# A change to a kernel

A Trainium2 kernel in raw Bass for eight cores. Each change is traced through the code before it is run; then its result is given, and at the end why.

## The inputs

From the reference program:

~~~python
D_MODEL = 1024
BATCH = 4
SEQ = 4096
DEPTH = 2
DEC_BATCH = 32
DEC_SEQ = 32
PAST_LEN = 4096
CHUNK = 64
N_MIXERS = 2
N_ATTN_LAYERS = (DEPTH + 1) // 2
N_GMLP_LAYERS = DEPTH // 2
HEAD_DIM = 64
N_HEADS = D_MODEL // HEAD_DIM
N_KV_HEADS = 4
GQA_GROUP = N_HEADS // N_KV_HEADS
WINDOW = 128
WIN_CHUNKS = WINDOW // CHUNK
QKV_DIM = (N_HEADS + 2 * N_KV_HEADS) * HEAD_DIM
GMLP_CHUNK = 128
GMLP_HALF = 3 * D_MODEL
GMLP_GROUPS = 8
GMLP_GROUP_DIM = GMLP_HALF // GMLP_GROUPS
D_FF = 4 * D_MODEL
PLE_DIM = 256
EPS = 1e-6
NEG_INF = -1e30
kernel_name = 'hybrid_swa_sink_gmlp_stream_step'
def setup_inputs(seed: int = 0) -> dict:
    key = jax.random.key(seed)
    ks = jax.random.split(key, 24)
    f32 = jnp.float32
    nrm = lambda k, shape, scale: jax.random.normal(k, shape, f32) * scale
    win_rows = min(WINDOW, PAST_LEN)
    return {
        'x_prompt': nrm(ks[0], (BATCH, SEQ, D_MODEL), 1.0),
        'x_sample': nrm(ks[1], (DEC_BATCH, DEC_SEQ, D_MODEL), 1.0),
        'p_prompt': nrm(ks[2], (DEPTH, BATCH, SEQ, PLE_DIM), 1.0),
        'p_sample': nrm(ks[3], (DEPTH, DEC_BATCH, DEC_SEQ, PLE_DIM), 1.0),
        'cache_k': nrm(ks[4], (N_ATTN_LAYERS, DEC_BATCH, win_rows, N_KV_HEADS, HEAD_DIM), 1.0),
        'cache_v': nrm(ks[5], (N_ATTN_LAYERS, DEC_BATCH, win_rows, N_KV_HEADS, HEAD_DIM), 1.0),
        'g_mix': 1.0 + nrm(ks[6], (DEPTH, D_MODEL), 0.05),
        'g_ffn': 1.0 + nrm(ks[7], (DEPTH, D_MODEL), 0.05),
        'g_ple': 1.0 + nrm(ks[8], (DEPTH, D_MODEL), 0.05),
        'attn_w_qkv': nrm(ks[9], (N_ATTN_LAYERS, D_MODEL, QKV_DIM), D_MODEL ** -0.5),
        'attn_q_norm': 1.0 + nrm(ks[10], (N_ATTN_LAYERS, HEAD_DIM), 0.05),
        'attn_k_norm': 1.0 + nrm(ks[11], (N_ATTN_LAYERS, HEAD_DIM), 0.05),
        'attn_sinks': nrm(ks[12], (N_ATTN_LAYERS, N_HEADS), 1.0),
        'attn_w_o': nrm(ks[13], (N_ATTN_LAYERS, N_HEADS * HEAD_DIM, D_MODEL), (N_HEADS * HEAD_DIM) ** -0.5),
        'gmlp_w_uv': nrm(ks[14], (N_GMLP_LAYERS, D_MODEL, 2 * GMLP_HALF), D_MODEL ** -0.5),
        'gmlp_v_norm': 1.0 + nrm(ks[15], (N_GMLP_LAYERS, GMLP_HALF), 0.05),
        'gmlp_w_s': nrm(ks[16], (N_GMLP_LAYERS, GMLP_GROUPS, GMLP_CHUNK, GMLP_CHUNK), 0.5 * GMLP_CHUNK ** -0.5),
        'gmlp_b_s': 1.0 + nrm(ks[17], (N_GMLP_LAYERS, GMLP_GROUPS, GMLP_CHUNK), 0.02),
        'gmlp_w_out': nrm(ks[18], (N_GMLP_LAYERS, GMLP_HALF, D_MODEL), GMLP_HALF ** -0.5),
        'ffn_w1': nrm(ks[19], (DEPTH, D_MODEL, D_FF), D_MODEL ** -0.5),
        'ffn_w2': nrm(ks[20], (DEPTH, D_FF, D_MODEL), D_FF ** -0.5),
        'ple_w_proj': nrm(ks[21], (DEPTH, PLE_DIM, D_MODEL), PLE_DIM ** -0.5),
        'ple_w_gate': nrm(ks[22], (DEPTH, D_MODEL, D_MODEL), D_MODEL ** -0.5),
    }
~~~

## The kernel

This version passes the check below. Parts that the changes do not touch are left out, as marked.

~~~python
from contextlib import ExitStack
import numpy as np
import concourse.bass as bass
import concourse.mybir as mybir
from concourse.bass_utils import run_bass_kernel_spmd
F32 = mybir.dt.float32
BF16 = mybir.dt.bfloat16
AF = mybir.ActivationFunctionType
ALU = mybir.AluOpType
AX = mybir.AxisListType
EPS = 1e-6
N_HEADS = 16
SLOPES = [2.0 ** (-8.0 * (h + 1) / N_HEADS) for h in range(N_HEADS)]
NEG = -32768.0
NST = 2
TPS = 8
TP = TPS * 128
TMAX = TP + 128
NTOK = NST * TP + 128
NWB = 6
SLOT = 4096
AW = 73728 // 2
CN_G = 0
CN_QK = 48
CN_QS = 50
CN_SINK = 58
CN_VG = 74
CN_N = 98
GCOL = {"n0": 0, "nh": 0, "gn": 8, "fn0": 16, "fn1": 24, "pn0": 32, "pn1": 40}
def groups_of(st):
    return [(0, 512), (512, 512)] + ([(TP, 128)] if st == NST - 1 else [])
def tiles_of(t0, n):
    return range(t0 // 128, (t0 + n) // 128)
def by_chunk(ph, gi):
    return ph in ("gn", "n0", "nh")
def pooled(ph, gi):
    return ph == "nh" or ph == "n0" and gi != 0
def norm_tail(st, ph, gi, lag=0):
    out = [[] for _ in range(lag)] + [([] if by_chunk(ph, gi) else [("nm", st, ph, gi)]) + [("rs", st, ph, gi)]]
    if not ph.startswith("fn"):
        out += [[("ap", st, ph, gi, c), ("ap", st, ph, gi, c + 1)] for c in range(0, 8, 2)]
    return out
def unslot(slots):
    return [s for slot in slots for s in slot]
def pairwise(x, y):
    n = max(len(x), len(y))
    return [(x[i] if i < len(x) else []) + (y[i] if i < len(y) else []) for i in range(n)]
def merged(*parts):
    live = [[list(p), float(t), 0.0] for p, t in parts]
    out = []
    while live:
        s = min(live, key=lambda x: x[2] / x[1])
        if not s[0]:
            live.remove(s)
            continue
        steps, cost = s[0].pop(0)
        s[2] += cost
        out += steps
    return out
def flat(bundles):
    return [s for steps, _ in bundles for s in steps]
def small(gi):
    return gi in ("h", 2)
def head_job(kind, st, gi, c):
    return (kind, st, gi, c // 4 * 4 if small(gi) else c)
def qkv_bundles(st, gi, n, halo=False):
    out, wait = [], []
    if small(gi):
        jobs = [("kp", st, gi, 0)] + ([] if halo else [("qp", st, gi, 0), ("qp", st, gi, 4)])
        for j in jobs:
            out.append(([j + (0,)] + wait, 2048))
            out.append(([j + (1,)], 2048))
            wait = [("hb",) + j]
            if j[0] == "kp":
                out.append(([("vp", st, gi, 0 if halo else TPS)] + wait, 2048))
                wait = []
        return out + [([], 1024), (wait, 0)]
    lag = 2 if gi == 0 else 1
    for c in [("kp", st, gi, p) for p in range(2)]:
        out.append(([c + (0,), c + (1,)], 8 * n))
        wait.append(("hb",) + c)
    for t in tiles_of(*groups_of(st)[gi]):
        out.append(([("vp", st, gi, t)] + wait[:1], 8 * 256))
        wait = wait[1:]
    for q in [("qp", st, gi, c) for c in range(8)]:
        due = len(wait) - lag + 1
        out.append(([q + (0,)] + wait[:max(due, 0)] + [q + (1,)], 8 * n))
        wait = wait[max(due, 0):] + [("hb",) + q]
    out += [([w], 512) for w in wait]
    return out
def pooled_norm(st, ph, gi):
    out = [[("psq", st, ph, gi, c)] for c in range(2)]
    out += [[("nm", st, ph, gi, c)] + ([("psq", st, ph, gi, c + 2)] if c < 6 else []) for c in range(8)]
    return out + norm_tail(st, ph, gi)
def doubled(slots):
    return [slots[i] + (slots[i + 1] if i + 1 < len(slots) else []) for i in range(0, len(slots), 2)]
def threaded(bundles, slots, first):
    out = []
    for i, (steps, cost) in enumerate(bundles):
        j = i - first
        out.append((steps + (slots[j] if 0 <= j < len(slots) else []), cost))
    return out + [(x, 512) for x in slots[max(0, len(bundles) - first):]]
def attn_bundles(st, tiles):
    units = [(t, g) for t in tiles for g in range(4)]
    out = []
    for i in range(len(units) + 3):
        if i < len(units):
            for half in range(2):
                out.append(([("sc", st) + units[i] + (half,)], 1024))
        if 2 <= i < len(units) + 2:
            out.append(([("pv", st) + units[i - 2]], 1024))
        if i >= 3 and units[i - 3][1] == 3:
            out.append(([("tr", st, units[i - 3][0])], 1024))
    return out
def sample_bundles(st):
    out = []
    for g in range(4):
        out += [([("ss", st, g, kt)], 1024) for kt in range(2)]
        if g:
            out.append(([("spv", st, g - 1)], 1300))
    out += [([], 1024), ([("spv", st, 3)], 1300), ([], 1024), ([("tr", st, TPS)], 1024)]
    return out
def wo_bundles(st, gi, n, wait=()):
    out = []
    for dc in range(8):
        out.append(([("wo", st, gi, dc, 0)], 4 * max(n, 128)))
        steps = [("wo", st, gi, dc, 1), ("cp", st, "fn0", gi, dc), ("sq", st, "fn0", gi, dc)]
        if dc == 1:
            steps += wait
        out.append((steps, 4 * max(n, 128)))
    return out, unslot(norm_tail(st, "fn0", gi))
def blocks8(kind, st, tag, ph, ng):
    seq = [(dc, gi) for dc in range(6) for gi in range(ng)] + [(dc, gi) for gi in range(ng) for dc in (6, 7)]
    out, wait = [], []
    for dc, gi in seq:
        out.append((kind, st) + tag + (dc, gi))
        out += wait
        if kind == "wx":
            out.append(("cp", st, ph, gi, dc))
        out.append(("sq", st, ph, gi, dc))
        wait = unslot(norm_tail(st, ph, gi)) if dc == 7 and gi == 0 else []
    return out, [norm_tail(st, ph, gi, gi if ng == 3 else 1) for gi in range(1, ng)]
def ffn_steps(st, l, wait):
    ng = len(groups_of(st))
    out = []
    for f in range(32):
        for gi in range(ng):
            out.append(("w1", st, l, f, gi))
            out += wait.pop(0) if wait else []
    more, tails = blocks8("w2", st, (l,), "pn%d" % l, ng)
    return out + more, tails
def ple_bundles(st, l, gi, n, wait):
# ... lines 153 to 163 left out
    if l == 1:
        return out, []
    tail = norm_tail(st, "gn", gi)
    return out, [[("sq", st, "gn", gi, 7)], [("nm", st, "gn", gi, 6)], [("nm", st, "gn", gi, 7)] + tail[0]] + tail[1:]
def gate_bundles(st, l, tails):
    grp = groups_of(st)
    out, wait = [], tails[0]
    late = []
    if len(tails) > 1:
        wait, late = pairwise(wait, tails[1][:3]), tails[1][3:]
    for gi in range(len(grp)):
        bundles, wait = ple_bundles(st, l, gi, grp[gi][1], pairwise(wait, late) if gi == 1 else wait)
        out += [list(steps) for steps, _ in bundles]
    return out, wait
def rv_tiles(s):
    return [TPS] if s[2] == 2 else list(range(TPS))
def gmlp_steps(st, wait):
    grp = groups_of(st)
    ng = len(grp)
    out = []
    for gi in range(ng):
        for j in range(2):
            for t in tiles_of(*grp[gi]):
                out.append(("vv", st, gi, j, t))
                out += wait.pop(0) if wait else []
    order = [2, 0, 1] if ng == 3 else [0, 1]
    for j in range(2, 8):
        for gi in order:
            out += [("vv", st, gi, j, t) for t in tiles_of(*grp[gi])]
            if j == 7 and gi == 2:
                out.append(("rv", st, gi))
    queue = []
    for g in range(8):
        for j in range(3):
            for gi in range(ng):
                out.append(("uu", st, g, j, gi))
                if (g, j, gi) == (0, 0, 1):
                    out.append(("rv", st, 0))
                queue.append(("sp", st, g, j, gi))
                if len(queue) > 6:
                    out.append(queue.pop(0))
    out += queue
    more, tails = blocks8("wx", st, (), "fn1", ng)
    return out + more, unslot_pairs(tails)
def unslot_pairs(tails):
    wait = []
    for t in tails:
        wait = pairwise(wait, t)
    return wait
def stage_order(st):
    last = st == NST - 1
    grp = groups_of(st)
    ng = len(grp)
    out = [("begin", st)]
    if st == 0:
        out.append(("clear", 0))
        for c in range(8):
            out += [("sq", 0, "n0", 0, c), ("nm", 0, "n0", 0, c)]
        out += unslot(norm_tail(0, "n0", 0))
        out += flat(threaded(qkv_bundles(0, 0, 512), doubled(pooled_norm(0, "nh", "h")), 9))
        out += flat(qkv_bundles(0, "h", 128, halo=True))
        rest = [(slot, 1600) for slot in pooled_norm(0, "n0", 1)]
    else:
        qkv = threaded(qkv_bundles(st, 0, 512), doubled(pooled_norm(st, "n0", 2)), 0)
        out += flat(threaded(qkv, pooled_norm(st, "n0", 1), 4))
        rest = []
    rest += qkv_bundles(st, 1, 512)
    out += merged((attn_bundles(st, range(0, 4)), 58000), (rest, 74000 if st else 92000))
    wo, wait = wo_bundles(st, 0, 512)
    if last:
        wo = qkv_bundles(st, 2, 128) + wo
    out += merged((attn_bundles(st, range(4, 8)), 58000), (wo, 45000 if last else 33000))
    wo, wait = wo_bundles(st, 1, 512, wait)
    if not last:
        out.append(("halo", st))
        out += flat(wo)
    else:
        out += merged((sample_bundles(st), 18000), (wo, 33000))
        wo, wait = wo_bundles(st, 2, 128, wait)
        out += flat(wo)
    steps, tails = ffn_steps(st, 0, [[], wait])
    out += steps
    gates, wait = gate_bundles(st, 0, tails)
    out += unslot(gates)
    steps, wait = gmlp_steps(st, wait)
    out += steps
    steps, tails = ffn_steps(st, 1, wait)
    out += steps
    gates, _ = gate_bundles(st, 1, tails)
    if not last:
        gates[1].append(("clear", 1))
        for c in range(8):
            gates[3 + c].append(("sq", 1, "n0", 0, c))
            gates[5 + c].append(("nm", 1, "n0", 0, c))
        for i, slot in enumerate(norm_tail(1, "n0", 0)):
            gates[(12, 13, 14, 14, 15)[i]] += slot
    return out + unslot(gates)
ORDER = [s for st in range(NST) for s in stage_order(st)]
class Count:
    def __init__(self):
        self.n = 0
        self.at = {}
    def mark(self, key):
        self.n += 1
        self.at[key] = self.n
    def __getitem__(self, key):
        return self.at[key]
WBLOCKS = []
for _st in range(NST):
    WBLOCKS += [("wkv", _st), ("wq0", _st), ("wq1", _st), ("wo0", _st), ("wo1", _st)]
    for _l in range(2):
        if _l == 1:
            WBLOCKS += [("v%d" % j, _st) for j in range(8)]
            WBLOCKS += [("u%d" % j, _st) for j in range(8)]
            WBLOCKS += [("x%d" % j, _st) for j in range(8)]
        WBLOCKS += [("a%d%d" % (_l, j), _st) for j in range(8)]
        WBLOCKS += [("b%d%d" % (_l, j), _st) for j in range(8)]
        WBLOCKS += [("p%d" % _l, _st), ("g%d0" % _l, _st), ("g%d1" % _l, _st)]
WIDX = {b: i for i, b in enumerate(WBLOCKS)}
def weights_of(s):
    k, st = s[0], s[1]
    if k in ("kp", "vp"):
        return ["wkv"]
    if k == "qp":
        return ["wq%d" % (s[3] // 4)]
    if k == "wo":
        return ["wo%d" % (s[3] // 4)]
    if k == "w1":
        return ["a%d%d" % (s[2], s[3] // 4)]
    if k == "w2":
        return ["b%d%d" % (s[2], s[3])]
    if k == "pg":
        return ["p%d" % s[2], "g%d%d" % (s[2], s[4] // 4)]
    if k == "vv":
        return ["v%d" % s[3]]
    if k == "uu":
# ... lines 300 to 303 left out
BANK = {}
FULL = {}
STAT = Count()
SQ = Count()
RING = {}
RINGREL = {}
PSQ = Count()
PRING = {}
SU = Count()
ACCREL = {}
RS = Count()
AP = Count()
NA = Count()
RH = Count()
AD = Count()
ADREL = {}
HID = Count()
H = Count()
PU = {}
PUREL = {}
PR = Count()
US = Count()
SSQ = Count()
RVD = Count()
RVA = Count()
GN = Count()
VG = Count()
WLAST = {}
def tabulate():
    used = [0] * 8
    filled = [0] * 8
    ring = {}
    def take(key, banks, name=None):
        name = name or tuple(banks)
        i = ring.get(name, 0)
        ring[name] = i + 1
        b = banks[i % len(banks)]
        used[b] += 1
        BANK[key] = (b, used[b])
        if key[0] not in ("rs", "hb"):
            filled[b] += 1
            FULL[key] = filled[b]
    pool = None
    pu = 0
    holder = {}
    user = {}
    nring = 0
    for s in ORDER:
        k, st = s[0], s[1]
        if k == "begin":
            pool = [0, 1, 2]
        elif k == "sq":
            SQ.mark(s)
            region = (2 if s[3] == "h" else s[3], s[2].startswith("pn"))
            if by_chunk(*s[2:4]):
                nring += 1
                RING[s] = nring
                RINGREL[nring] = ("nm",) + s[1:]
            elif s[4] == 0:
                ACCREL[s] = user.get(region)
            else:
                SU.mark(s)
                nring += 1
                RING[s] = nring
                RINGREL[nring] = s if s[4] < 7 else ("nm",) + s[1:4]
            if s[4] == 7 and region[1] and not by_chunk(*s[2:4]):
                user[region] = s
        elif k == "psq":
            PSQ.mark(s)
            PRING[PSQ.n] = ("nm",) + s[1:]
        elif k == "cp":
            NA.mark(s)
        elif k == "nm":
            bank = 5 if s[2] == "nh" else 3 if s[2] == "fn0" else 3 + s[3]
            if s[:4] == ("nm", 0, "n0", 1):
                bank = 2
            if len(s) == 4 or s[4] == 0:
                take(("rs",) + s[1:4], [bank])
            STAT.mark(s)
        elif k == "rs":
            RS.mark(s)
        elif k == "ap":
            AP.mark(s)
            user[2 if s[3] == "h" else s[3], False] = s
        elif k in ("kp", "qp"):
            if s[4] == 0:
                take(s[:4], [0, 1, 2, 6, 7] if s[2] == 0 else [0, 1] if s[2] == 2 else pool)
            else:
                hb = ("hb",) + s[:4]
                SQ.mark(hb)
                nring += 1
                RING[hb] = nring
                RINGREL[nring] = hb
        elif k == "hb":
            take(s, [3])
            STAT.mark(s)
            RH.mark(s)
            AD.mark(s)
            ADREL[AD.n] = ("job", s[1:])
        elif k == "vp":
            take(s, [0, 1, 2, 6, 7] if s[2] == 0 else [0, 1] if s[2] == 2 else pool)
        elif k == "sc":
            take(s, [4, 5] if s[2] < 4 else [4, 5, 2])
            PU[s] = (pu // 2 % 4, pu % 2)
            PUREL[s] = holder.get(PU[s])
            holder[PU[s]] = ("pv",) + s[1:4]
            pu += 1
        elif k in ("pv", "spv"):
            take(s, [6, 7])
        elif k == "tr":
            take(s, [6, 7])
        elif k == "ss":
            take(s, [4, 5, 2])
            if s[3]:
                PU[s] = (s[2], 0)
                PUREL[s] = holder.get(PU[s])
            else:
                PUREL[s] = ("spv", st, s[2] - 2) if s[2] >= 2 else None
        elif k == "wo":
            if s[4] == 0:
                take(s[:4], [0, 1])
        elif k == "w1":
            pool = [0, 1, 2, 6, 7]
            take(s, pool)
            AD.mark(s)
            HID.mark(s)
            ADREL[AD.n] = ("hid", s)
        elif k == "w2":
            take(s, pool)
            H.mark(s)
            user[s[4], False] = s
        elif k == "pg":
            take(s + ("p",), pool)
            take(s + ("g",), pool)
            AD.mark(s)
            H.mark(s)
            ADREL[AD.n] = ("h", s)
        elif k == "vv":
            take(s, pool)
            SSQ.mark(s)
        elif k == "rv":
# ... lines 445 to 452 left out
        elif k == "uu":
            take(s, pool)
            US.mark(s)
        elif k == "sp":
            take(s, pool)
            PR.mark(s)
        elif k == "wx":
            take(s, pool)
        job = {"pg": s + ("g",)}.get(k, s[:4] if k in ("kp", "qp", "wo") else s)
        for name in weights_of(s):
            WLAST[name, st] = job
tabulate()
UKEY = {n: s[1:] for s, n in US.at.items()}
def build_program():
    nc = bass.Bass("TRN2", target_bir_lowering=False)
    def din(name, shape):
        return nc.dram_tensor(name, list(shape), F32, kind="ExternalInput").ap()
    def dout(name, shape):
        return nc.dram_tensor(name, list(shape), F32, kind="ExternalOutput").ap()
    xT = din("xT", [128, 8, NTOK])
    xhT = din("xhT", [128, 8, 128])
    pTd = din("pTd", [2, 128, 2, NTOK])
    ckz = din("ckz", [128, 4, 4, 128])
# ... lines 476 to 502 left out
    def sem(name):
        return es.enter_context(nc.semaphore(name))
    def sb(name, shape, dt):
        return es.enter_context(nc.sbuf_tensor(name, list(shape), dt))
# ... lines 507 to 514 left out
    bias4 = sb("bias4", [128, 6, 128], BF16)
# ... lines 516 to 532 left out
    pb = [es.enter_context(nc.psum_tensor(f"pb{i}", [128, 512], F32)) for i in range(8)]
    def carve(lo, shape, dt):
# ... lines 535 to 538 left out
        else:
            ap = arena[:, lo // 2:lo // 2 + n]
            assert lo + 2 * n <= 2 * AW
        if len(shape) == 2:
            ap = ap.rearrange("p (a b) -> p a b", a=shape[0])
        elif len(shape) == 3:
            ap = ap.rearrange("p (a b c) -> p a b c", a=shape[0], b=shape[1])
        return ap
# ... lines 547 to 552 left out
    hTh = carve(46720, [8, 128], F32)
# ... lines 554 to 562 left out
    SLB = 9 * 384 * 2
# ... lines 564 to 596 left out
    kvi = sem("kv_cleared")
    wl = [sem(f"w_loaded{i}") for i in range(NWB)]
    xl = [[sem(f"x_loaded{gi}_{c}") for c in range(8)] for gi in range(3)]
    ys = [[sem(f"y_stored{gi}_{c}") for c in range(8)] for gi in range(2)]
    ys2 = sem("y_stored2")
    xpl = [sem(f"xp_loaded{c}") for c in range(8)]
    cnl = sem("cn_loaded")
    hhl = sem("halo_x_loaded")
    bl = sem("bias_loaded")
    pl = sem("p_loaded")
    wsl = sem("spatial_loaded")
# ... lines 608 to 611 left out
    N_INI = 9
    def span_all(st):
        return TP + (128 if st == NST - 1 else 0)
    P_LOADS = {(0, 0): 16, (0, 1): 32, (1, 0): 48, (1, 1): 64}
    def xcount(st, gi):
        return 16 * (st + 1) if gi < 2 else 16
    def wslot(name, st):
        i = WIDX[name, st]
        return i % NWB, 16 * (i // NWB + 1)
    def wview(name, st, a, b):
        return wring[WIDX[name, st] % NWB][:, 0:a * b].rearrange("p (c f) -> p c f", c=a)
    def hview(s, c):
        _, st, ph, gi = s[:4]
        t0, n = (0, 128) if gi == "h" else groups_of(st)[gi]
        if ph == "nh":
            return hTh[:, c, :]
        if ph == "n0" and st == 1 and gi == 0:
            return xp[:, c, :]
        return hT[:, c, t0:t0 + n]
    def rsview(ph, gi, t0, n):
        return rs_t[:, TP:TP + 128] if ph == "nh" else rs_t[:, t0:t0 + n]
    def accview(st, ph, gi):
        if ph.startswith("pn"):
            return adr[gi][:] if gi < 2 else acc2
        t0, n = (TP, 128) if gi == "h" else groups_of(st)[gi]
        return rs_t[:, t0:t0 + n]
    def span(st, gi):
        return (0, 128) if gi == "h" else groups_of(st)[gi]
    def kjob(st, t, g):
        if t < 0:
            return head_job("kp", 0, "h", g // 2)
        return head_job("kp", st, gi_of(st, t), g // 2)
    def vjob(st, t):
        if t < 0:
            return ("vp", 0, "h", 0)
        return ("vp", st, next(i for i, x in enumerate(groups_of(st)) if t in tiles_of(*x)), t)
    def head_cols(job):
        kind, st, gi, _ = job
        return (256 if kind == "kp" else 512) if small(gi) else span(st, gi)[1]
    def gi_of(st, t):
        return next(i for i, x in enumerate(groups_of(st)) if t in tiles_of(*x))
    def kv_of(st, t, g):
        if t < 0:
            return khal[:, g, :], vhal[:, g, :]
        return kz[:, g, t * 128:(t + 1) * 128], va[:, t, g, :]
    def pe_program():
        pe = nc.tensor
        seen = set()
        def first(key):
            new = key not in seen
            seen.add(key)
            return new
        def weights(name, st, a, b):
            if first((name, st)):
                slot, value = wslot(name, st)
                pe.wait_ge(wl[slot], value)
            return wview(name, st, a, b)
        def bank(job):
            b, n = BANK[job]
            if n > 1:
                pe.wait_ge(ev[b], n - 1)
            return pb[b], full[b]
        def evicted(job):
            if first(("evicted", job)):
                b, n = BANK[job]
                pe.wait_ge(ev[b], n)
        def normed(st, ph, gi, c):
            if first(("ap", st, ph, gi, c)):
                pe.wait_ge(aps, AP["ap", st, ph, gi, c])
        def copied(st, ph, gi, c):
            if first(("cp", st, ph, gi, c)):
                pe.wait_ge(nas, NA["cp", st, ph, gi, c])
        pe.wait_ge(inis, N_INI)
        for s in ORDER:
            k, st = s[0], s[1]
            if k == "nm":
# ... lines 688 to 691 left out
                if use > 1 and chunk in ((), (0,)):
                    pe.wait_ge(ev[b], use - 1)
                sq = ("sq", st, ph, gi) + (chunk or (7,))
                if pooled(ph, gi):
                    i = PSQ[("psq",) + sq[1:]]
# ... lines 697 to 704 left out
                pe.matmul(pb[b][:, 0:n], ones_d[:], x[:, 0:n], start=chunk in ((), (0,)), stop=chunk in ((), (7,))).then_inc(stat, 1)
            elif k in ("kp", "qp"):
                _, _, gi, c, half = s
                t0, n = span(st, gi)
                w = weights(weights_of(s)[0], st, 8, 512)
                if half == 0:
                    out, done = bank(s[:4])
                else:
                    b, _ = BANK[s[:4]]
                    out, done = pb[b], full[b]
                f0 = c % 4 * 128
                if small(gi):
                    many = 1 if k == "kp" else 2
                    todo = [(i, kc) for i in range(many * half, many * half + many) for kc in range(8)]
                else:
                    todo = [(0, kc) for kc in range(4 * half, 4 * half + 4)]
                for i, kc in todo:
                    normed(st, "nh" if gi == "h" else "n0", gi, kc)
                    x = nTh[:, kc, :] if gi == "h" else nT[:, kc, t0:t0 + n]
                    f = f0 + 128 * i
                    ins = pe.matmul(out[:, i * n:(i + 1) * n], w[:, kc, f:f + 128], x, start=(kc == 0), stop=(kc == 7))
                if half:
                    ins.then_inc(done, 1)
            elif k == "hb":
                n = head_cols(s[1:])
                out, _ = bank(s)
                pe.wait_ge(sqs, SQ[s])
                pe.matmul(out[:, 0:n], blk1[:], sqr[(RING[s] - 1) % 3][:, 0:n], start=True, stop=True).then_inc(stat, 1)
            elif k == "vp":
                _, _, gi, t = s
                w = weights("wkv", st, 8, 512)
                out, done = bank(s)
                for kc in range(8):
                    normed(st, "nh" if gi == "h" else "n0", gi, kc)
                    x = nTh[:, kc, :] if gi == "h" else nT[:, kc, t * 128:(t + 1) * 128]
                    ins = pe.matmul(out[:, 0:256], x, w[:, kc, 256:512], start=(kc == 0), stop=(kc == 7))
                ins.then_inc(done, 1)
            elif k == "sc":
                _, _, t, g, half = s
                if st == 0 and t == 0:
                    if first("bias"):
                        pe.wait_ge(bl, 16)
                if first(("kv", st)):
                    pe.wait_ge(kvi, 2 + 3 * st)
                if t == 0 and st == 1 and first("halo"):
                    pe.wait_ge(halos, 2)
                pbi = 2 if (st == 0 and t == 0) else 0
                out, done = bank(s)
                pe.matmul(out[:], identb[:], bias4[:, pbi:pbi + 2, :].rearrange("p a b -> p (a b)").unsqueeze(1).to_broadcast([128, 2, 256]), start=True, stop=False)
                for hl in range(2):
                    c = (g // 2) * 4 + 2 * half + hl
                    evicted(head_job("qp", st, gi_of(st, t), c))
                    for kt in range(2):
                        if t - 1 + kt >= 0 or st == 0:
                            evicted(kjob(st, t - 1 + kt, g))
                        o = hl * 256 + kt * 128
                        ins = pe.matmul(out[:, o:o + 128], kv_of(st, t - 1 + kt, g)[0], qT[:, c, t * 128:(t + 1) * 128], start=False, stop=(hl == 1 and kt == 1))
                ins.then_inc(done, 1)
            elif k == "pv":
                _, _, t, g = s
                out, done = bank(s)
                for kt in range(2):
                    if t - 1 + kt >= 0 or st == 0:
                        evicted(vjob(st, t - 1 + kt))
                for hh in range(4):
                    sc = ("sc", st, t, g, hh // 2)
                    evicted(sc)
                    slot, half = PU[sc]
                    for kt in range(2):
                        o = (hh % 2) * 256 + kt * 128
                        ins = pe.matmul(out[:, hh * 65:(hh + 1) * 65], Pu[slot][:, half, o:o + 128], kv_of(st, t - 1 + kt, g)[1], start=(kt == 0), stop=(kt == 1))
                ins.then_inc(done, 1)
            elif k == "ss":
                _, _, g, kt = s
                t = TPS
                if first("cache"):
                    pe.wait_ge(kcl, 80)
                out, done = bank(s)
                c0 = g // 2 * 4
                pe.matmul(out[:], identb[:], bias4[:, 4 + (kt == 0), :].unsqueeze(1).to_broadcast([128, 4, 128]), start=True, stop=False)
                evicted(head_job("qp", st, gi_of(st, t), c0))
                if kt:
                    evicted(kjob(st, t, g))
                    ins = pe.matmul(out[:].rearrange("p (h q) -> p h q", h=4), kz[:, g, t * 128:(t + 1) * 128], qT[:, c0:c0 + 4, t * 128:(t + 1) * 128], start=False, stop=True)
                else:
                    oq = out[:].rearrange("p (h b q) -> p h b q", h=4, b=4)
# ... lines 791 to 794 left out
            elif k == "spv":
                _, _, g = s
                out, done = bank(s)
                evicted(vjob(st, TPS))
                for kt in range(2):
                    evicted(("ss", st, g, kt))
                slot, half = PU["ss", st, g, 1]
                for hh in range(4):
                    for kt in range(5):
                        x = pz[g % 2][:, kt * 512 + hh * 128:kt * 512 + (hh + 1) * 128] if kt < 4 else Pu[slot][:, half, hh * 128:(hh + 1) * 128]
                        v = vca[:, kt, g, :] if kt < 4 else va[:, TPS, g, :]
                        ins = pe.matmul(out[:, hh * 65:(hh + 1) * 65], x, v, start=(kt == 0), stop=(kt == 4))
                ins.then_inc(done, 1)
            elif k == "tr":
                _, _, t = s
                sample = t == TPS
                for g in range(4):
                    evicted(("spv", st, g) if sample else ("pv", st, t, g))
                out, done = bank(s)
                bv = out[:].bitcast(BF16)
                ot = otok[0 if sample else t % 2]
# ... lines 816 to 818 left out
            elif k == "wo":
# ... lines 820 to 824 left out
                if half == 0:
                    out, done = bank(s[:4])
                else:
                    b, _ = BANK[s[:4]]
# ... lines 829 to 833 left out
            elif k == "w1":
                _, _, l, f, gi = s
                t0, n = span(st, gi)
                w = weights("a%d%d" % (l, f // 4), st, 8, 512)
                out, done = bank(s)
                for kc in range(8):
                    copied(st, "fn%d" % l, gi, kc)
                    ins = pe.matmul(out[:, 0:n], w[:, kc, f % 4 * 128:(f % 4 + 1) * 128], nT[:, kc, t0:t0 + n], start=(kc == 0), stop=(kc == 7))
                ins.then_inc(done, 1)
            elif k == "w2":
                _, _, l, dc, gi = s
                t0, n = span(st, gi)
                w = weights("b%d%d" % (l, dc), st, 32, 128)
                out, done = bank(s)
                for f in range(32):
                    if f in (0, 28, 29, 30, 31) and first(("hid", st, l, gi, f)):
                        pe.wait_ge(hids, HID["w1", st, l, f if f else 27, gi])
                    ins = pe.matmul(out[:, 0:n], w[:, f, :], hid[:, f, t0:t0 + n], start=(f == 0), stop=(f == 31))
                ins.then_inc(done, 1)
            elif k == "pg":
                _, _, l, gi, dc = s
                t0, n = span(st, gi)
                wp = weights("p%d" % l, st, 2, 1024)
                if first(("pT", st, l)):
                    pe.wait_ge(pl, P_LOADS[st, l])
                out, done = bank(s + ("p",))
                for kc in range(2):
                    ins = pe.matmul(out[:, 0:n], wp[:, kc, dc * 128:(dc + 1) * 128], pT[:, kc, t0:t0 + n], start=(kc == 0), stop=(kc == 1))
                ins.then_inc(done, 1)
                wg = weights("g%d%d" % (l, dc // 4), st, 8, 512)
                out, done = bank(s + ("g",))
                for kc in range(8):
                    normed(st, "pn%d" % l, gi, kc)
                    ins = pe.matmul(out[:, 0:n], wg[:, kc, dc % 4 * 128:(dc % 4 + 1) * 128], nT[:, kc, t0:t0 + n], start=(kc == 0), stop=(kc == 7))
                ins.then_inc(done, 1)
            elif k == "vv":
                _, _, gi, j, t = s
                w = weights("v%d" % j, st, 8, 384)
                out, done = bank(s)
                for kc in range(8):
                    normed(st, "gn", gi, kc)
                    ins = pe.matmul(out[:, 0:384], nT[:, kc, t * 128:(t + 1) * 128], w[:, kc, :], start=(kc == 0), stop=(kc == 7))
                ins.then_inc(done, 1)
            elif k == "uu":
                _, _, g, j, gi = s
                t0, n = span(st, gi)
                w = weights("u%d" % g, st, 8, 384)
                out, done = bank(s)
                for kc in range(8):
                    ins = pe.matmul(out[:, 0:n], w[:, kc, j * 128:(j + 1) * 128], nT[:, kc, t0:t0 + n], start=(kc == 0), stop=(kc == 7))
                ins.then_inc(done, 1)
            elif k == "sp":
                _, _, g, j, gi = s
                t0, n = span(st, gi)
                out, done = bank(s)
                if first("spatial"):
                    pe.wait_ge(setup2, 2)
                for i, t in enumerate(tiles_of(t0, n)):
                    if first(("gn", st, t)):
                        pe.wait_ge(gns, GN[st, t])
# ... lines 894 to 906 left out
    def act_program():
        act = nc.scalar
        def square(key, src, n):
            i = RING[key]
            if i > 3:
                user = RINGREL[i - 3]
                if user[0] == "sq":
                    act.wait_ge(sus, SU[user])
                else:
                    act.wait_ge(stat, STAT[user])
            act.activation(sqr[(i - 1) % 3][:, 0:n], src, AF.Square).then_inc(sqs, 1)
        def ad_slot(key):
            i = AD[key]
            if i > 3:
                how, of = ADREL[i - 3]
                if how == "job":
                    b, n = BANK[of]
                    act.wait_ge(ev[b], n)
                elif how == "hid":
                    act.wait_ge(hids, HID[of])
                else:
                    act.wait_ge(hs, H[of])
            return adr[(i - 1) % 3]
# ... lines 930 to 932 left out
        for s in ORDER:
            k, st = s[0], s[1]
            if k == "sq":
# ... lines 936 to 951 left out
                if c == 0 and not by_chunk(ph, gi):
                    if ph == "fn1" and st == NST - 1:
                        act.wait_ge(gst, 128)
                    if ph.startswith("pn"):
                        act.wait_ge(hids, HID["w1", st, int(ph[2]), 31, len(groups_of(st)) - 1])
                    user = ACCREL[s]
                    if user and user[0] == "ap":
# ... lines 959 to 973 left out
            elif k == "rs":
# ... lines 975 to 978 left out
                act.wait_ge(stat, STAT[("nm", st, ph, gi) + ((7,) if by_chunk(ph, gi) else ())])
                act.activation(r, pb[b][:, 0:n], AF.Ln, bias=epsb[:], scale=1.0).then_inc(ev[b], 1)
                act.wait_ge(ev[b], use)
                act.activation(r, r, AF.Exp, scale=(-1.0 if ph.startswith("fn") else -0.5)).then_inc(rss, 1)
# ... lines 983 to 988 left out
            elif k == "hb":
# ... lines 990 to 992 left out
                act.wait_ge(stat, STAT[s])
                act.activation(r[:, 0:n], pb[b][:, 0:n], AF.Ln, bias=epsb[:], scale=1.0).then_inc(ev[b], 1)
                act.wait_ge(ev[b], use)
                act.activation(r[:, 0:n], r[:, 0:n], AF.Exp, scale=-0.5).then_inc(rhs_, 1)
# ... lines 997 to 1043 left out
            elif k == "rv":
                tl = rv_tiles(s)
                v = rsv_t[:, tl[0]:tl[-1] + 1]
                act.wait_ge(rvd, RVD[st, tl[-1]])
                act.activation(v, v, AF.Ln, bias=epsb[:], scale=1.0 / 3072).then_inc(rva, 1)
                act.wait_ge(rva, RVA[s + ("ln",)])
                act.activation(v, v, AF.Exp, scale=-0.5).then_inc(rva, 1)
# ... lines 1051 to 1058 left out
    def dve_program():
# ... lines 1060 to 1074 left out
        for s in ORDER:
# ... lines 1076 to 1197 left out
            elif k == "sp":
# ... lines 1199 to 1207 left out
                x = pb[b][:, 0:n].rearrange("p (t i) -> p t i", i=i)
                bias = bbc[:, g * 128:g * 128 + i].unsqueeze(1).to_broadcast([128, n // i, i])
                dve.scalar_tensor_tensor(sg[:, 0:n].rearrange("p (t i) -> p t i", i=i), x, cnt[:, CN_VG + cc:CN_VG + cc + 1], bias, ALU.mult, ALU.add).then_inc(ev[b], 1)
                dve.wait_ge(ev[b], use)
                ub, un = BANK[("uu",) + s[1:]]
# ... lines 1213 to 1215 left out
    def pool_program():
# ... lines 1217 to 1219 left out
        pool.affine_select(out=adr[0][:, 0:128], in_=adr[0][:, 0:128], pattern=[[-1, 128]], compare_op=ALU.not_equal, fill=1.0, base=0, channel_multiplier=1).then_inc(pinis, 1)
        source = {"wkv": w_kv, "wq0": w_q[0], "wq1": w_q[1], "wo0": w_o[0], "wo1": w_o[1]}
        for j in range(8):
            source.update({"v%d" % j: w_v[j], "u%d" % j: w_u[j], "x%d" % j: w_x[j]})
# ... lines 1224 to 1227 left out
        def load_p(st, l):
            n = span_all(st)
            pool.dma_start(out=pT[:, :, 0:n], in_=pTd[l, :, :, st * TP:st * TP + n]).then_inc(pl, 16)
        def load_block(i):
# ... lines 1232 to 1242 left out
            if i == 0:
                for c in range(2):
                    pool.wait_ge(xl[0][c], 16)
            pool.dma_start(out=wview(name, st, a, f), in_=src).then_inc(wl[i % NWB], 16)
        for i in range(3):
            load_block(i)
        pool.dma_start(out=bias4[:], in_=cbias).then_inc(bl, 16)
        after = {("psq", 0, "n0", 1, 7): [3, 4, 5]}
        for i in range(NWB, len(WBLOCKS)):
            job = WLAST[WBLOCKS[i - NWB]]
            job = job[:-1] if job[0] == "pg" else job
            if WBLOCKS[i] in (("wo0", 1), ("wo1", 1), ("a00", 1)):
                job = ("psq", 1, "n0", 1, 7)
            after.setdefault(job, []).append(i)
        for s in ORDER:
# ... lines 1258 to 1267 left out
            elif s == ("tr", NST - 1, 0):
# ... lines 1269 to 1271 left out
                pool.wait_ge(kvi, 5)
                for b4 in range(4):
                    pool.dma_start(out=vca[:, b4, :, 0:64], in_=cvv[:, b4, :, :]).then_inc(kcl, 16)
                pool.wait_ge(aps, AP["ap", NST - 1, "n0", 0, 7])
                for i in range(2):
                    pool.memset(pz[i], 0.0).then_inc(pzs, 1)
            elif s[0] == "psq":
                _, st, ph, gi, c = s
                n = span(st, gi)[1]
                i = PSQ[s]
                if i > 2:
                    pool.wait_ge(stat, STAT[PRING[i - 2]])
                if ph == "nh":
                    pool.wait_ge(hhl, 16)
                else:
                    pool.wait_ge(xl[gi][c], xcount(st, gi))
                pool.tensor_tensor(tph[(i - 1) % 2][:, 0:n], hview(s, c), hview(s, c), ALU.mult).then_inc(psqs, 1)
            if s[0] == "sq" and s[4] > 0 and not by_chunk(*s[2:4]):
                _, st, ph, gi, c = s
                n = span(st, gi)[1]
                x = sqr[(RING[s] - 1) % 3][:, 0:n]
                pool.wait_ge(sqs, SQ[s])
                if c > 1:
                    pool.wait_ge(sus, SU["sq", st, ph, gi, c - 1])
                pool.tensor_tensor(x if c == 7 else accview(st, ph, gi), accview(st, ph, gi), x, ALU.add).then_inc(sus, 1)
            job = s[:4] if s[0] in ("qp", "wo") and s[4] else s
            for i in after.pop(job, []):
                load_block(i)
                if i == NWB - 1:
                    load_p(0, 0)
        assert not after
    def sp_program():
        sp = nc.sync
        def load_x(st, gi, c):
            t0, n = groups_of(1)[gi]
            sp.dma_start(out=hT[:, c, t0:t0 + n], in_=xT[:, c, st * TP + t0:st * TP + t0 + n]).then_inc(xl[gi][c], 16)
        sp.dma_start(out=cnt[:], in_=cn).then_inc(cnl, 16)
        for c in range(8):
            load_x(0, 0, c)
        sp.wait_ge(wl[WIDX["wq0", 0]], 16)
        sp.dma_start(out=hTh, in_=xhT).then_inc(hhl, 16)
        sp.wait_ge(wl[WIDX["wq1", 0]], 16)
        for c in range(8):
            load_x(0, 1, c)
        for c in range(8):
            sp.wait_ge(xl[1][c], 16)
        sp.dma_start(out=wsf, in_=wsT.rearrange("s p g i -> p s g i")).then_inc(wsl, 16)
        sp.dma_start(out=trl, in_=trilT).then_inc(wsl, 16)
        sp.dma_start(out=bbc[:], in_=bsd.partition_broadcast(128)).then_inc(wsl, 16)
        sp.dma_start(out=nks0, in_=ck[:, 32:128, :]).then_inc(outs, 16)
        sp.dma_start(out=nvs0, in_=cv[:, 32:128, :]).then_inc(outs, 16)
        for c in range(8):
            load_x(1, 2, c)
        for s in ORDER:
            k, st = s[0], s[1]
            if k == "vp" and s[2] != "h" and st == NST - 1 and s[3] >= TPS - 1:
                i = s[3] - TPS + 1
                sp.wait_ge(nvst, i + 1)
                sp.dma_start(out=nvs1 if i else nvp, in_=stg[i]).then_inc(outs, 16)
            elif k == "hb" and s[1:] == ("kp", NST - 1, 2, 0):
                sp.wait_ge(kfs, 4)
                sp.dma_start(out=nkT, in_=kf32).then_inc(outs, 16)
            elif k == "rv" and s[2] == 2:
                for j in range(8):
                    sp.wait_ge(vgs, j + 1)
                    sp.dma_start(out=gvs[:, j * 384:(j + 1) * 384], in_=vgr[j]).then_inc(gst, 16)
            elif k == "vv" and s == ("vv", NST - 1, 0, 2, 0):
                sp.wait_ge(aps, AP["ap", st, "gn", 2, 7])
                for j in range(8):
                    sp.dma_start(out=vgr[j], in_=vgd[j * 384:(j + 1) * 384].partition_broadcast(128)).then_inc(vgl, 16)
            elif k == "w2" and s == ("w2", 0, 1, 7, 1):
                sp.wait_ge(hs, H[s])
                for c in range(8):
                    sp.dma_start(out=xp[:, c, :], in_=xT[:, c, TP:TP + 512]).then_inc(xpl[c], 16)
            elif k == "pg" and s[2] == 1:
                _, _, _, gi, dc = s
                t0, n = span(st, gi)
                sp.wait_ge(hs, H[s])
                sp.dma_start(out=yT[:, dc, st * TP + t0:st * TP + t0 + n], in_=hT[:, dc, t0:t0 + n]).then_inc(ys[gi][dc] if gi < 2 else ys2, 16)
                if st == 0 and dc >= 2:
                    for c in range(dc - 2, dc - 1 if dc < 7 else 8):
                        sp.wait_ge(ys[gi][c], 16)
                        load_x(1, gi, c)
        for gi in range(2):
# ... lines 1356 to 1382 left out
_PROG = {}
def make_in_maps(inp, n_cores):
# ... lines 1385 to 1389 left out
    def kblocks(w, cols):
        k, n = w.shape
        return np.ascontiguousarray(w.reshape(k // 128, 128, n // cols, cols).transpose(2, 1, 0, 3))
# ... lines 1393 to 1403 left out
    qk = np.stack([np.tile(f(inp["attn_q_norm"])[0], 2), np.tile(f(inp["attn_k_norm"])[0], 2)], 1)
# ... lines 1405 to 1413 left out
    for core in range(n_cores):
# ... lines 1415 to 1418 left out
        m["xT"] = tok(np.concatenate([xp[b, hf * half:(hf + 1) * half], xs1], 0))
        m["xhT"] = tok(xp[b, half - 128:half]) if hf == 1 else np.zeros((128, 8, 128), np.float32)
        m["pTd"] = np.stack([tok(np.concatenate([pp[l, b, hf * half:(hf + 1) * half], ps_[l, 4 * core:4 * core + 4].reshape(128, 256)], 0)) for l in range(2)])
        ckc = ckk[4 * core:4 * core + 4]
# ... lines 1423 to 1446 left out
    for core in range(n_cores):
# ... lines 1448 to 1463 left out
def kernel(**inputs):
    n_cores = 8
    if "p" not in _PROG:
        _PROG["p"] = build_program()
    nc = _PROG["p"]
    in_maps = make_in_maps(inputs, n_cores)
    res = run_bass_kernel_spmd(nc, in_maps, core_ids=list(range(n_cores)))
    return assemble(res.results, n_cores)
~~~

## The check

Each version is built for the chip and then run in the instruction-level simulator with its race detector on. The run must end, and the outputs must be finite and agree with the reference within bounds. A version can fail by a data race, a semaphore race, a deadlock, NaN or inf, wrong values, a read of memory that it has not written, or a refusal by the build. The simulator fills memory that was never written with NaN and refuses most reads of bytes that still belong to an earlier tile.

## Change 1, to the kernel above

~~~diff
--- before.py
+++ after.py
@@ -220,15 +220,17 @@
         for c in range(8):
             out += [("sq", 0, "n0", 0, c), ("nm", 0, "n0", 0, c)]
         out += unslot(norm_tail(0, "n0", 0))
-        out += flat(threaded(qkv_bundles(0, 0, 512), doubled(pooled_norm(0, "nh", "h")), 9))
-        out += flat(qkv_bundles(0, "h", 128, halo=True))
-        rest = [(slot, 1600) for slot in pooled_norm(0, "n0", 1)]
+        qkv = qkv_bundles(0, 0, 512)
+        slots = pooled_norm(0, "n0", 1)
+        out += flat(threaded(qkv, slots[:len(qkv) - 8], 8))
+        rest = [(slot, 1600) for slot in slots[len(qkv) - 8:] + doubled(pooled_norm(0, "nh", "h"))]
+        rest += qkv_bundles(0, "h", 128, halo=True)
     else:
-        qkv = threaded(qkv_bundles(st, 0, 512), doubled(pooled_norm(st, "n0", 2)), 0)
-        out += flat(threaded(qkv, pooled_norm(st, "n0", 1), 4))
+        slots = pooled_norm(st, "n0", 1) + doubled(norm_tail(st, "n0", 2)[1:])
+        out += flat(threaded(qkv_bundles(st, 0, 512), slots, 0))
         rest = []
     rest += qkv_bundles(st, 1, 512)
-    out += merged((attn_bundles(st, range(0, 4)), 58000), (rest, 74000 if st else 92000))
+    out += merged((attn_bundles(st, range(0, 4) if st else (1, 2, 3, 0)), 58000), (rest, 74000 if st else 92000))
     wo, wait = wo_bundles(st, 0, 512)
     if last:
         wo = qkv_bundles(st, 2, 128) + wo
@@ -257,6 +259,9 @@
             gates[5 + c].append(("nm", 1, "n0", 0, c))
         for i, slot in enumerate(norm_tail(1, "n0", 0)):
             gates[(12, 13, 14, 14, 15)[i]] += slot
+        for i, slot in enumerate(pooled_norm(1, "n0", 2)[:10]):
+            gates[2 + i] += slot
+        gates[12] += norm_tail(1, "n0", 2)[0]
     return out + unslot(gates)
 ORDER = [s for st in range(NST) for s in stage_order(st)]
 class Count:
@@ -374,7 +379,7 @@
         elif k == "cp":
             NA.mark(s)
         elif k == "nm":
-            bank = 5 if s[2] == "nh" else 3 if s[2] == "fn0" else 3 + s[3]
+            bank = 2 if s[2] == "nh" else 3 if s[2] == "fn0" else 3 + s[3]
             if s[:4] == ("nm", 0, "n0", 1):
                 bank = 2
             if len(s) == 4 or s[4] == 0:
@@ -387,7 +392,7 @@
             user[2 if s[3] == "h" else s[3], False] = s
         elif k in ("kp", "qp"):
             if s[4] == 0:
-                take(s[:4], [0, 1, 2, 6, 7] if s[2] == 0 else [0, 1] if s[2] == 2 else pool)
+                take(s[:4], [0, 1, 6, 7] if s[2] == 0 else [0, 1] if s[2] == 2 or k == "kp" else pool)
             else:
                 hb = ("hb",) + s[:4]
                 SQ.mark(hb)
@@ -401,7 +406,7 @@
             AD.mark(s)
             ADREL[AD.n] = ("job", s[1:])
         elif k == "vp":
-            take(s, [0, 1, 2, 6, 7] if s[2] == 0 else [0, 1] if s[2] == 2 else pool)
+            take(s, [2, 5] if s[2] == 0 else [0, 1] if s[2] == 2 else [2])
         elif k == "sc":
             take(s, [4, 5] if s[2] < 4 else [4, 5, 2])
             PU[s] = (pu // 2 % 4, pu % 2)
@@ -741,9 +746,8 @@
                 ins.then_inc(done, 1)
             elif k == "sc":
                 _, _, t, g, half = s
-                if st == 0 and t == 0:
-                    if first("bias"):
-                        pe.wait_ge(bl, 16)
+                if first("bias"):
+                    pe.wait_ge(bl, 16)
                 if first(("kv", st)):
                     pe.wait_ge(kvi, 2 + 3 * st)
                 if t == 0 and st == 1 and first("halo"):
@@ -1308,11 +1312,10 @@
         sp.dma_start(out=cnt[:], in_=cn).then_inc(cnl, 16)
         for c in range(8):
             load_x(0, 0, c)
-        sp.wait_ge(wl[WIDX["wq0", 0]], 16)
-        sp.dma_start(out=hTh, in_=xhT).then_inc(hhl, 16)
         sp.wait_ge(wl[WIDX["wq1", 0]], 16)
         for c in range(8):
             load_x(0, 1, c)
+        sp.dma_start(out=hTh, in_=xhT).then_inc(hhl, 16)
         for c in range(8):
             sp.wait_ge(xl[1][c], 16)
         sp.dma_start(out=wsf, in_=wsT.rearrange("s p g i -> p s g i")).then_inc(wsl, 16)
~~~

### Trace

1. Hunks in order.
 - `stage_order`, st 0: chunk norm of (n0, 1) threaded into qkv gi 0 from bundle 8. Halo norm and halo qkv move into `rest`, merged with attention. Tile order becomes (1, 2, 3, 0).
 - `stage_order`, st 1: slots are `pooled_norm(1,"n0",1)` plus the doubled ap slots of gi 2, from bundle 0.
 - Gates of stage 0, layer 1: the first ten slots of `pooled_norm(1,"n0",2)` go to gates[2..11], its rs to gates[12].
 - `tabulate`: nh statistic bank 5 to 2; kp/qp gi 0 on [0,1,6,7]; kp otherwise [0,1]; vp gi 0 on [2,5], h and gi 1 on [2].
 - PE `sc`: the `bl` wait moves to the first sc of any tile.
 - SP: the hTh load moves behind the eight gi 1 loads; the `wq0` wait goes.

2. Lengths. `qkv_bundles(0,0,512)` gives 2 kp, 4 vp, 8 qp and 2 trailing hb bundles (lag 2 leaves two), 16 in all. `pooled_norm(0,"n0",1)` has 2+8+1+4 = 15 slots. `slots[:8]` land on bundles 8 to 15. Slots 8 to 14 (nm 6, nm 7, rs, four ap pairs) go to `rest`, followed by 8 doubled nh slots. No step is lost or duplicated.

3. Does PE meet sc of tile 0 before the halo kp? It calls `evicted(kjob(0, -1, g))`, which would hang in that order. In `merged`, sc of unit 12 is reached after 24 sc, 10 pv and 2 tr bundles: 36·1024 = 36864, over 58000 = 0.636. The 15 slots at 1600 are 24000, and halo qkv adds 3·2048: 30144/92000 = 0.33. kp, vp and hb of the halo all precede tile 0. Tiles 1 to 3 need only gi 0 keys. This closes on the weights.

4. Bank 2 in stage 0. vp tiles 0 to 3 take 2, 5, 2, 5 at bundles 2 to 5. nm (n0, 1, 0) is slot 2, bundle 10, and takes bank 2 next; gi 0 kp/qp no longer use it. Its eight matmuls accumulate to nm 7 in `rest`, then rs evicts it. Attention beside it uses 4, 5 (t < 4) and 6, 7. nh takes bank 2 after that rs, vp h after nh's rs, then vp gi 1 four times, then qp through pool [0,1,2]. Each first use waits `ev[b] >= use-1`. No start flag can fall inside another open group: the Trainium skill's PSUM page says such a flag clears the bits of the whole bank, but here the bank has one holder at a time.

5. Can a kp or qp hold a bank that its own hb needs freed? gi 0: kp take 0, 1, qp 0 to 7 take 6, 7, 0, 1, 6, 7, 0, 1. qp 4 half 0 needs bank 6 from qp 0, whose hb was emitted inside qp 2. qp 2 on bank 0 needs kp 0, whose hb comes with the first vp. gi 1: the (0,1) ring gives kp h bank 0, then kp 1, 0; their hbs come in the vp bundles before qp 0 takes bank 0. With lag 1 successive qp use different banks. A vp is evicted at its own step, so one bank serialises without a cycle.

6. Pool and SP in stage 0. psq n0 runs through bundle 15: slot 7 holds nm 5 and psq 7, so blocks 3, 4, 5 and `load_p(0,0)` still come out before block 6. psq 7 waits `xl[1][7] >= 16`; SP issues that after `wq1`, block 2, which Pool loads up front. nh psq waits `hhl`, issued right afterwards with no wait on attention. psq i waits for the nm of i−2, earlier in PE order in every doubled slot ([nm 0, psq 2, nm 1, psq 3]). No cycle.

7. Tile order and otok. `otok[t % 2]` is now used as 1, 0, 1, 0 and tile 4 then takes 0 again. Question: can the evictor overwrite otok[0] while PE still transposes? Tile 2's tr is emitted at i = 10; tile 0's first pv is unit 12, emitted at i = 14. Tile 0's own tr is at i = 18, the end of the merge, before every pv of tile 4. Eviction of a pv needs that pv's completion increment, and the skill's TensorE page states that matmuls start and complete in program order. So the reading tr is finished. The eviction code is left out: a wait there on tr(t−2) by key would, for tile 2, name a later tr. The printed lines show no such wait and do not require one.

8. `wo` for gi 0 must see all four tr evictions; lines 820 to 824 are left out, so whether it names each tile or only tile 3 is not visible. Pu rotation follows ORDER through `PU`, `PUREL` and `holder`, so it adapts to the tile order. The bias view still goes by `t == 0`, and `bl` is now waited before the first sc, tile 1, which also reads `bias4`. That moved wait is needed and present.

9. hTh and nTh lifetime. `hTh = carve(46720, [8, 128], F32)` covers arena bytes 46720 to 50815 and is now read while tiles 1 to 3 write attention buffers. The other carve offsets are left out, so an overlap with Pu or otok cannot be tested. The halo scratch is the access this change exposes most.

10. Gates, stage 0. gates[2] psq 0, [3] psq 1, [4] nm 0 and psq 2, up to [11] nm 7, [12] rs. Existing code indexes gates[15], so the slots exist. Bank is 3+2 = 5; gate jobs use [0,1,2,6,7], pn1 statistics 3 and 4, n0 gi 0 bank 3. Bank 5 is therefore free during accumulation, and rs evicts it before stage 1's vp gi 0 takes [2,5]. Inputs: hT columns 1024 to 1151 for stage 1, loaded by `load_x(1, 2, c)` near the start; `xcount(1,2)` is 16 and psq waits for it. Stage 0 has no gi 2 to overwrite them.

11. rs result. It lies in rs_t[:, 1024:1152] from gates[12] until the ap slots of stage 1. Other writers of these columns include nh (stage 0, earlier), and fn accumulators and later rs results for gi 2, which follow ap. The value survives. Keyed counters RS, STAT, PSQ and AP are marked in ORDER, so rs gi 2 before rs gi 1 stays consistent on every engine.

12. tph during the gates. Its address is left out. Pool writes it where `hid` could have lain; the reload of the last w2 block is queued on Pool behind that w2 job, but its wait is in left-out `load_block`. In the printed lines no conflict appears.

13. Stage 1 threading: 15 + 2 = 17 slots over 16 bundles, the last appended by `slots[max(0, 16):]`. ap gi 2 precedes qkv gi 2. nm (1, n0, 1) uses bank 4, freed by rs at slot 10, before any sc takes 4. psq (1, n0, 1, 7) at bundle 7 still triggers wo0, wo1, a00, whose slots p1, g10, g11 had their last use in the gates.

14. Weighing. Nothing printed fails: ordering, banks and counts close. The remaining hazards sit in unseen lines: arena overlap of hTh or nTh with attention scratch (a race), and tile-order assumptions in the tr and wo code. The riskiest new access is the overwrite of otok[0] by tile 0 and then tile 4, closed by `ins.then_inc(done, 1)` of a pv that follows the tr on PE. The forecast is that the version passes.

Verdict before the run: it passes the check (chance of passing: 68 in 100).

### Result

The version passed the check.

## Why change 1 passed

A near version failed with a data race:

~~~text
RaceCondition: Single-core race (core 0)
READ(bias4) without proper synchronization with prior op WRITE(bias4) that updates bias_loaded to 16, but this READ only waited on bias_loaded >= 0. The prior op is SDMA packets on SWDGE queue 0 (qPoolDynamic) engines 0,1,2,3,4,5,6,7,8,9,10,11,12,13,14,15 (#3 on engine 0).
Prior Instruction I-264 :  PL DMACopy out=[dt.bfloat16@bias4_set:[[768, 128], [1, 768]]] in=[dt.float32@cbias_set:[[768, 128], [1, 768]]] queue=qPoolDynamic mode=Copy oob_is_err=True cce_op=AluOpType.bypass single_packet=False ant_dge_precooked=False  update:S[bias_loaded]+=16
[cut]
~~~

From that version to this one:

~~~diff
--- before.py
+++ after.py
@@ -393,5 +393,5 @@
         elif k in ("kp", "qp"):
             if s[4] == 0:
-                take(s[:4], [0, 1, 6, 7] if s[2] == 0 else [0, 1] if s[2] == 2 else pool)
+                take(s[:4], [0, 1, 6, 7] if s[2] == 0 else [0, 1] if s[2] == 2 or k == "kp" else pool)
             else:
                 hb = ("hb",) + s[:4]
@@ -747,7 +747,6 @@
             elif k == "sc":
                 _, _, t, g, half = s
-                if st == 0 and t == 0:
-                    if first("bias"):
-                        pe.wait_ge(bl, 16)
+                if first("bias"):
+                    pe.wait_ge(bl, 16)
                 if first(("kv", st)):
                     pe.wait_ge(kvi, 2 + 3 * st)
~~~

The easiest break is the bias table's load. Stage 0 now runs attention tiles as `(1, 2, 3, 0)`, so the first `sc` PE meets is tile 1, and every `sc` opens with a matmul that reads `bias4`. `if first("bias"):` followed by `pe.wait_ge(bl, 16)` now fires at that first `sc`; later reads follow it in PE order.

The near version guarded that wait with `if st == 0 and t == 0:`. Tiles 1 to 3 therefore read `bias4` before PE had waited on `bl`. That matches the message: the DMA write raises `bias_loaded` to 16, the read waited only for `>= 0`. The reading instruction is cut off, so that it is tile 1's first `sc` is likely. The earlier passing kernel had the same guard, but its order `range(0, 4)` put tile 0 first.

The rule, from code and message: a read of DMA-written bytes must be ordered behind that DMA's completion, here by a wait on its semaphore; the DMA page says only the full 16 means all data landed.

The other hunk guards a further fault, which the near version also held but its message does not show. On `pool` = [0, 1, 2], the second gi 1 `kp` would take bank 2. The first gi 1 `vp`, now on [2], would wait for its eviction, whose `hb` comes later on PE: likely a deadlock, since the eviction code is left out.

The trace in hindsight. The forecast was right. Step 8 decided it: tile 1 "also reads `bias4`. That moved wait is needed and present." Step 5 also closed the `kp` bank cycle: halo `kp` on bank 0, then gi 1 on 1 and 0, recounted the same.

Step 14 ranked otok[0] above the bias read, although the near run shows the bias wait was the line that mattered.

Steps 7, 8, 9 and 12 rested on left-out lines: the otok eviction, `wo` for gi 0, the carve offsets, and the address of tph with `load_block`. The pass settles those four doubts for the simulator; nothing follows for a chip.

To carry over. When tiles or jobs are reordered, find each wait issued only under a condition on one particular tile, and check that it still precedes the first reader in the new order.
